# A change to a kernel

A Trainium2 kernel in Tile. Each change is traced through the code before it is run; then its result is given, and at the end why.

## The inputs

From the reference program:

~~~python
D_MODEL = 1024
BATCH = 1
SEQ = 128
DEPTH = 2
DEC_BATCH = 1
DEC_SEQ = 512
PAST_LEN = 256
GRID_W = 64
HEAD_DIM = 64
MIX_WIDTH = D_MODEL
GROUP_W = MIX_WIDTH // 4
H_A = GROUP_W // HEAD_DIM
KV_A = 2
H_B = GROUP_W // HEAD_DIM
KV_B = 2
WINDOW = 128
ATT_BLOCK = 128
ROPE_BASE = 10000.0
W_C = GROUP_W
C_BLOCKS = 4
C_BLOCK_W = W_C // C_BLOCKS
CONV_W = 4
CONV_PAD_L = 2
LRU_C = 8.0
H_D = GROUP_W // HEAD_DIM
RET_CHUNK = 128
D_FF = 2816
N_MOD = 9
EPS = 1e-6
NEG_INF = -1e30
IN_SPLITS = (H_A * HEAD_DIM, KV_A * HEAD_DIM, KV_A * HEAD_DIM,
             H_B * HEAD_DIM, KV_B * HEAD_DIM, KV_B * HEAD_DIM,
             W_C, W_C,
             GROUP_W, GROUP_W, GROUP_W, GROUP_W)
IN_WIDTH = sum(IN_SPLITS)
kernel_name = 'hybrid_prefix_diffusion_step'
_first_inputs = setup_inputs
_narrow_inputs = setup_inputs
~~~

The reference program's inputs, by name, type and shape:

~~~text
x_prompt: float32 [1, 128, 1024]
x_sample: float32 [1, 512, 1024]
cache_a_k: float32 [1, 2, 256, 2, 64]
cache_a_v: float32 [1, 2, 256, 2, 64]
cache_b_k: float32 [1, 2, 256, 2, 64]
cache_b_v: float32 [1, 2, 256, 2, 64]
state_c: float32 [1, 2, 2, 256]
state_d: float32 [1, 2, 2, 4, 64, 64]
c: float32 [1, 1024]
c_ctx: float32 [1024]
norm1_g: float32 [2, 1024]
norm2_g: float32 [2, 1024]
norm3_g: float32 [2, 1024]
w_mod: float32 [2, 1024, 9216]
b_mod: float32 [2, 9216]
ffn1_wg: float32 [2, 1024, 2816]
ffn1_wu: float32 [2, 1024, 2816]
ffn1_wd: float32 [2, 2816, 1024]
ffn2_wg: float32 [2, 1024, 2816]
ffn2_wu: float32 [2, 1024, 2816]
ffn2_wd: float32 [2, 2816, 1024]
w_in: float32 [2, 1024, 2560]
w_out: float32 [2, 1024, 1024]
a_qn: float32 [2, 64]
a_kn: float32 [2, 64]
a_sink: float32 [2, 4]
b_qn: float32 [2, 64]
b_kn: float32 [2, 64]
c_conv_w: float32 [2, 4, 256]
c_conv_b: float32 [2, 256]
c_wa: float32 [2, 2, 4, 64, 64]
c_ba: float32 [2, 2, 256]
c_wx: float32 [2, 2, 4, 64, 64]
c_bx: float32 [2, 2, 256]
c_lambda: float32 [2, 2, 256]
d_theta: float32 [2, 2, 4]
d_norm_g: float32 [2, 256]
~~~

## The kernel

This version passes the check below. Parts that the changes do not touch are left out, as marked.

~~~python
import concourse.bass as bass
import concourse.tile as tile
from concourse import mybir
F32 = mybir.dt.float32
F32R = mybir.dt.float32r
BF = mybir.dt.bfloat16
AF = mybir.ActivationFunctionType
OP = mybir.AluOpType
AX = mybir.AxisListType.X
L = 2
T = 640
CTX = 128
KC = 8
FF = 22
PARTS = ((0, 4), (4, 8), (8, 12), (12, 16), (16, 19), (19, 22))
PLAIN = ((5, 4), (4, 3))
ONPOOL = (1, 1)
SUMS = (2, 1)
CONSTS = 4
NMOD = ((48, 40), (40, 0))
AHEAD = 2
DEEP = 7
TICKS = (3.0, 0.3, 0.8, 1.0)
HALF = ((320, 640), (0, 320))
EPS = 1e-6
SLOT = 648
NSLOT = 41
NTHIN = 14
NALT = 5
NWIDE = 15
NLAST = (6, 3)
LEAD = 1
APART = (0, 6, 7)
SUM_AT = 50
BC_AT = 80
SUM1 = 1
BC1 = 4
ORDER = (
    "CaCCCCvLvrLarvvvLLLbsLvpLrprbrssrqsrsrLsptrsLpppqLp|!sputpLsptcqpcmccpMmqMmmcqtMmMmmqmMMmmqMqMcmcqMm"
    "MuqmmqqccMMMmmmucMmMnnnuNcNNnnNnMNnnMNNmMncNncnnNNcnnNnNmnNNNMnNnNNnMccnMNNN",) * L
def segs(a, b):
    out = []
    if a < CTX:
        out.append((a, min(b, CTX), 1))
    if b > CTX:
        out.append((max(a, CTX), b, 0))
    return out
def trunk(tc, A, O):
    nc = tc.nc
    V, S, G, PE, D = nc.vector, nc.scalar, nc.gpsimd, nc.tensor, nc.sync
    from contextlib import ExitStack, nullcontext
    with ExitStack() as es:
        cp = es.enter_context(tc.tile_pool(name="const", bufs=1))
        lp = es.enter_context(tc.tile_pool(name="layer", bufs=1))
        wp = es.enter_context(tc.tile_pool(name="work", bufs=NSLOT))
        pp = es.enter_context(tc.tile_pool(name="wide", bufs=NWIDE))
        sm = es.enter_context(tc.tile_pool(name="small", bufs=4))
        psum = {}
        def banks(two, one):
            if psum:
                psum["cm"].__exit__(None, None, None)
            psum["cm"] = tc.tile_pool(name="psum", bufs=1, space=bass.MemoryType.PSUM, reuse_waits="tile")
            psum.update(pool=psum["cm"].__enter__(), two=two, one=one)
        banks(3, 2)
        alt = {}
        def other():
            if alt:
                alt["cm"].__exit__(None, None, None)
            alt["cm"] = tc.tile_pool(name="alt", bufs=1, reuse_waits="tile")
            alt.update(pool=alt["cm"].__enter__(), n=0)
        def slot(name, dt=F32, w=SLOT):
            return wp.tile([128, w], dt, tag="w", name=name)
        def thin(name, w):
            return alt["pool"].tile([128, w], F32, tag="t", name=name, bufs=NTHIN)
        def tslot(name):
            alt["n"] += 1
            if alt["n"] > NALT:
                return slot(name, F32R, T)
            return alt["pool"].tile([128, T], F32R, tag="T", name=name, bufs=NALT)
        def wide(name, w=1024, dt=F32):
            return pp.tile([128, w], dt, tag="wide", name=name)
        def small(name, w, p=128):
            return sm.tile([p, w], F32, tag=name, name=name)
        def psS(name):
            return psum["pool"].tile([128, 1024], F32, tag="S", name=name, bufs=psum["two"])
        def psM(name):
            return psum["pool"].tile([128, 512], F32, tag="M", name=name, bufs=psum["one"])
        def load(name, w, src=None, dt=F32, pool=None, p=128):
            t = (pool or cp).tile([p, w], dt, name=name, tag=name)
            D.dma_start(out=t, in_=A[name] if src is None else src)
            return t
        def bcast(name, w, off=0, pool=None, tag=None):
            t = (pool or cp).tile([128, w], F32, name=tag or name, tag=tag or name)
            src = A[name]
            D.dma_start(out=t, in_=bass.AP(tensor=src.tensor, offset=src.offset + off, ap=[[0, 128], [1, w]]))
            return t
# ... lines 97 to 100 left out
        x = [cp.tile([128, T], F32, name=f"x{d}") for d in range(KC)]
# ... lines 102 to 107 left out
        ng32 = cp.tile([128, L * 24], F32, name="ng32")
        nb1 = cp.tile([128, KC], F32, name="nb1")
        ones = cp.tile([128, 1], F32, name="ones")
        V.memset(ones, 1.0)
        neghalf = cp.tile([128, 16], F32, name="neghalf")
# ... lines 113 to 117 left out
        tiles = {}
        fetched = {}
        def fetch(upto):
            while state["raw"] <= min(upto, len(raws) - 1):
                i = state["raw"]
                ap, n = raws[i]
                raw = wide("raw")
                dst = raw[:, :n]
                if len(ap.shape) == 3:
                    dst = dst.rearrange("p (a b) -> p a b", a=ap.shape[1])
                elif len(ap.shape) == 4:
                    dst = dst.rearrange("p (a b c) -> p a b c", a=ap.shape[1], b=ap.shape[2])
                D.dma_start(out=dst, in_=ap)
                tiles[i] = raw
                state["raw"] += 1
        def parts(src, n):
            if n <= 512:
                t = wide("wp", dt=F32R)
                hi, lo = t[:, :n], t[:, 512:512 + n]
            else:
                hi, lo = wide("whi", dt=F32R)[:, :n], wide("wlo", dt=F32R)[:, :n]
            def go():
                S.activation(hi, src, AF.Copy)
                V.tensor_sub(lo, src, hi.bitcast(F32))
            if state["hold"] is None:
                go()
            else:
                state["hold"].append(go)
            return hi, lo
        def take(ahead=2, deep=0):
            i = state["taken"]
            state["taken"] += 1
            while state["ready"] <= min(i + ahead, len(items) - 1):
                r, make = items[state["ready"]]
                fetch(r)
                fetched[state["ready"]] = make()
                state["ready"] += 1
            fetch(items[min(i + ahead + deep, len(items) - 1)][0])
            return fetched.pop(i)
        def plain(ap, n):
            raws.append((ap, n))
            r = len(raws) - 1
            items.append((r, lambda: parts(tiles.pop(r)[:, :n], n)))
        def halved(ap, n):
            raws.append((ap, 2 * n))
            r = len(raws) - 1
            items.append((r, lambda: parts(tiles[r][:, :n], n)))
            items.append((r, lambda: parts(tiles.pop(r)[:, n:2 * n], n)))
        def seven(gate, up):
            raws.append((gate, 1024))
            raws.append((up, 1024))
            r = len(raws) - 1
            st = {}
            def a11():
                st["g"] = tiles.pop(r - 1)
                return parts(st["g"][:, :512], 512)
            def s1():
                st["u"] = u = tiles.pop(r)
                st["s"] = wide("ws")
                V.tensor_add(st["s"][:, :512], u[:, :512], u[:, 512:])
                return parts(st["s"][:, :512], 512)
            def s2():
                V.tensor_sub(st["s"][:, 512:], st["s"][:, :512], st["g"][:, :512])
                return parts(st["s"][:, 512:], 512)
            def s4():
                st["s4"] = wide("ws")
                V.tensor_sub(st["s4"][:, :512], st["g"][:, 512:], st["s"][:, 512:])
                return parts(st["s4"][:, :512], 512)
            def s3():
                V.tensor_sub(st["s4"][:, 512:], st["g"][:, :512], st["u"][:, :512])
                return parts(st["s4"][:, 512:], 512)
            items.append((r - 1, a11))
            for make in (s1, s2, s4, s3, lambda: parts(st["g"][:, 512:], 512), lambda: parts(st["u"][:, 512:], 512)):
                items.append((r, make))
        def plan():
# ... lines 193 to 211 left out
        def ffn_units(l, w):
            for k0, k1 in PARTS:
                for f in range(k0, k1):
                    gu = [A["wgu"][l, w, f, i] for i in range(2)]
                    if f < PLAIN[l][w]:
                        for ap in gu:
                            plain(ap, 1024)
                    else:
                        seven(*gu)
                n = (k1 - k0) * 128
                for d in range(0, KC, 2):
                    halved(A["wd"][l, w, d:d + 2, :, k0 * 128:k1 * 128].rearrange("d p n -> p d n"), n)
        plan()
        def mm3(out, wh, wl, xh, xl, first, last, more=False):
            PE.matmul(out, wh, xh, start=first, stop=False, skip_group_check=more)
            PE.matmul(out, wh, xl, start=False, stop=False, skip_group_check=more)
            mark["pe"] = PE.matmul(out, wl, xh, start=False, stop=last, skip_group_check=more)
        def split(src, name, w=T):
            h = slot(name + "h", F32R, w)
            l = slot(name + "l", F32R, w)
            S.activation(h, src, AF.Copy)
            V.tensor_sub(l, src, h.bitcast(F32))
            return h, l
# ... lines 235 to 237 left out
        def mod_step(n=1):
            while n > 0 and modpos["i"] < len(modq):
                modq[modpos["i"]]()
                modpos["i"] += 1
                n -= 1
        def mod_until(key):
            while key not in modt:
                mod_step()
        cond = {}
        def load_cond():
            for c in range(2):
                t = wide("cond", 1024)
                src = A["cond"]
                D.dma_start(out=t, in_=bass.AP(tensor=src.tensor, offset=src.offset + c * 1024, ap=[[0, 128], [1, 1024]]))
                S.activation(t, t, AF.Silu)
                cond[c] = t
        def mod_row(l, g, k, c):
            if (l, g) not in modraw:
                modraw[(l, g)] = sm.tile([128, 2, KC], F32, tag="modraw", name="modraw", bufs=3)
            if c == 0:
                modraw["w"] = wide("wm")
                D.dma_start(out=modraw["w"], in_=A["wmod"][l, g * 8 + k])
            junk = slot("junk", BF, 1024)
            V.scalar_tensor_tensor(junk, modraw["w"], 1.0, cond[c], OP.mult, OP.mult,
                                   accum_out=modraw[(l, g)][:, c, k:k + 1])
        def mod_tick(l, g, k, c):
            def go():
                mod_row(l, g, k, c)
                if k == KC - 1 and c == 1:
                    mod_post(l, g, 0, KC)
            return go
        early = {}
        def after_start(n=""):
            st = ExitStack()
            for m in ("dma", "act" + n, "dve" + n):
                st.enter_context(tc.issue_after(mark[m].ins))
            return st
        def mod_load(k):
            early[k] = []
            for g in range(2):
                for i in range(2):
                    w = slot("wm", F32, 512)
                    mark["dma"] = D.dma_start(out=w, in_=A["wm0"][g * 8 + k, :, 512 * i:512 * i + 512])
                    early[k].append(w)
        def mod_first(k):
            p = psM("mod")
            for g in range(2):
                for i in range(2):
                    w = early[k][2 * g + i]
                    for q in range(4):
                        PE.matmul(p[32 * q:32 * q + 32, g * 128:g * 128 + 128], cs[:, 128 * i + 32 * q:128 * i + 32 * q + 32],
                                  w[:, q * 128:q * 128 + 128], start=i == 0, stop=i == 1)
            row = slot("mrow", F32, 256)
# ... lines 291 to 297 left out
        def mod_post(l, g, k0, k1, raw=None):
            if k0 == 0:
                modfin[(l, g)] = cp.tile([128, 2, KC], F32, name=f"mod{g}", tag=f"mod{g}", bufs=1)
# ... lines 301 to 328 left out
        def sumsq(d, a, b, apart):
            sq = nst.setdefault("sq", {})
            if d in apart and d not in sq:
                sq[d] = slot("sq", F32, T)
            if d in apart:
                S.activation(sq[d][:, a:b], x[d][:, a:b], AF.Square)
            else:
                t = slot("sqt", F32, T)
                S.activation(t[:, a:b], x[d][:, a:b], AF.Square)
                mark["sum"] = V.tensor_add(sq[0][:, a:b], sq[0][:, a:b], t[:, a:b])
# ... lines 339 to 352 left out
        def norm_bcast(half, p=None):
            r = nst[half]
            p = psM("nbc") if p is None else p
            for j in range(4):
                PE.transpose(p[:, 80 * j:80 * j + 80], r[:80, j:j + 1].to_broadcast([80, 128]), idn[:80, :80])
            nst[("b", half)] = p
        def norm_t(half, k, sc, t=None):
            a, b = HALF[half]
            p = nst[("b", half)]
            t = slot("nt", F32, T) if t is None else t
            for s0, s1, c in segs(a, b):
                V.scalar_tensor_tensor(t[:, s0:s1], x[k][:, s0:s1], sc[:, c, k:k + 1], p[:, s0 - a:s1 - a],
                                       OP.mult, OP.mult)
            return t
        def norm_h(half, k, h, t, sh, keep=False):
            a, b = HALF[half]
            if k not in h:
# ... lines 370 to 402 left out
        def quarters(h, q):
            for j, t4 in enumerate(q["t4"]):
                th, tl = h[j]
                S.activation(th[:, 320:], t4[:, 320:], AF.Copy)
                V.tensor_sub(tl[:, 320:], t4[:, 320:], th[:, 320:].bitcast(F32))
            one, two = slice(0, 320), slice(320, 640)
            cut = lambda t, c: (t[0][:, c], t[1][:, c])
            return {"11": [cut(h[j], one) for j in range(4)], "21": [cut(h[j + 4], one) for j in range(4)],
                    "22": [cut(h[j + 4], two) for j in range(4)], "t1": [cut(q["t12"][j], one) for j in range(4)],
                    "t2": [cut(q["t12"][j], two) for j in range(4)], "t4": [cut(h[j], two) for j in range(4)],
                    "t3": [cut(q["t3"][j // 2], (one, two)[j % 2]) for j in range(4)]}
        def gemm(out, unit, xs, a, b, off=0, nk=KC, ks=None, base=0):
            wh, wl = unit
            for k in range(nk) if ks is None else ks:
                w0 = off + k * 128
                xh, xl = xs[k]
                mm3(out[:, a - base:b - base], wh[:, w0:w0 + 128], wl[:, w0:w0 + 128], xh[:, a:b], xl[:, a:b], k == 0, k == nk - 1)
# ... lines 420 to 480 left out
        def ffn(l, w, nxt, nmod):
# ... lines 482 to 486 left out
            def tick(kind):
                acc[0] += TICKS[kind]
                if not cond or nmod == 0:
                    return
                if acc[1] is None:
                    acc[1] = acc[0] - TICKS[kind]
                    acc.append(modpos["i"])
                want = acc[2] + int(2 * nmod * min(1.0, (acc[0] - acc[1]) / (total - acc[1]) + 1e-9))
                mod_step(want - modpos["i"])
# ... lines 496 to 499 left out
            def strassen(q):
                X = psS("x")[:, :320]
                Y = psM("y")[:, :320]
                Z = psM("z")[:, :320]
# ... lines 504 to 533 left out
            for pi, (k0, k1) in enumerate(PARTS):
# ... lines 535 to 576 left out
                for _ in down(KC, 1, k1 - k0, hid, range(k0, k1), gate, end and nxt, n=NLAST[0]):
                    if not end:
                        tick(2)
        def down(nd, per, nk, xs, ks, gate, final=False, halves=False, n=0):
            def evac(d, pv, a, b, base=0):
                for s0, s1, c in segs(a, b):
                    V.scalar_tensor_tensor(x[d][:, s0:s1], pv[:, s0 - base:s1 - base], gate[:, c, d:d + 1], x[d][:, s0:s1],
                                           OP.mult, OP.add)
                if final:
                    sumsq(d, a, b, APART)
# ... lines 587 to 626 left out
        C = {}
        def mixer_consts():
# ... lines 629 to 631 left out
            idb = cp.tile([128, 128], BF, name="idb")
# ... lines 633 to 637 left out
            negsink = cp.tile([128, L * 4], F32, name="negsink")
            V.tensor_scalar(negsink, sink, -1.0, None, OP.mult)
            stc = cp.tile([128, L, 2, 2], F32, name="stc")
            temps = wide("temps")
            used = [0]
            def tiny(name, w):
                if name in ("lru_n", "lru_p", "lg", "nlg", "kdec", "dgain8"):
                    return cp.tile([128, w], F32, name=name)
                used[0] += w
                return temps[:, used[0] - w:used[0]]
            def atanh2(z, w, nm):
                z2 = tiny(nm + "z2", w)
                V.tensor_mul(z2, z, z)
                r = tiny(nm + "r", w)
                V.memset(r, 2.0 / 17.0)
                for k in range(7, -1, -1):
                    V.tensor_mul(r, r, z2)
                    V.tensor_scalar(r, r, 2.0 / (2 * k + 1), None, OP.add)
                V.tensor_mul(r, r, z)
                return r
# ... lines 658 to 721 left out
        def mixers(l):
            rcos, rsin, masks, idb, blk2, ccol, sink, negsink, stc, lru_n, lru_p, lg, nlg, kdec, dgain8 = [C[n] for n in "rcos rsin masks idb blk2 ccol sink negsink stc lru_n lru_p lg nlg kdec dgain8".split()]
            cc = ccol
            CW = lambda j, c: cc[:, l * 10 + c * 5 + j:l * 10 + c * 5 + j + 1]
            o1 = 10 * L
            BA = lambda d, c: cc[:, o1 + l * 4 + d * 2 + c:o1 + l * 4 + d * 2 + c + 1]
            o2 = 14 * L
            BX = lambda d, c: cc[:, o2 + l * 4 + d * 2 + c:o2 + l * 4 + d * 2 + c + 1]
# ... lines 730 to 732 left out
            DG = lambda c: dgain8[:, l * 2 + c:l * 2 + c + 1]
            SN = lambda d, c: lru_n[:, l * 4 + d * 2 + c:l * 4 + d * 2 + c + 1]
# ... lines 735 to 737 left out
            s0 = lp.tile([128, 2, 2, 64], F32, name="s0")
# ... lines 739 to 747 left out
            def tchunk(name):
                u = take()
                v = psS(name)[:, 192:832]
                for a, b in HALF:
                    gemm(v, u, h, a, b)
                return v
            ys = []
            def conv(v, c):
                xp = slot("xp")
                G.memset(xp[:, 0:2], 0.0)
                G.memset(xp[:, 130:133], 0.0)
                G.memset(xp[:, 645:646], 0.0)
                S.activation(xp[:, 2:130], v[:, 0:128], AF.Copy)
                S.activation(xp[:, 133:645], v[:, 128:640], AF.Copy)
                y = slot("y")
                V.tensor_scalar(y[:, :643], xp[:, 2:645], CW(2, c), CW(4, c), OP.mult, OP.add)
                for j in (0, 1, 3):
                    V.scalar_tensor_tensor(y[:, :643], xp[:, j:j + 643], CW(j, c), y[:, :643], OP.mult, OP.add)
                ys.append(y)
            conv(vcx, 0)
            act = {}
            def gates(c):
                y = ys[c]
                out = []
                for d in range(2):
                    for ax in range(2):
                        p = psS("gate")[:, 190:833]
                        wgt = wg[:, (d * 2 + ax) * 2 + c, :]
                        PE.matmul(p[:, 0:322], wgt, y[:, 0:322], start=True, stop=True)
                        PE.matmul(p[:, 322:643], wgt, y[:, 322:643], start=True, stop=True)
                        t = slot("ri")
                        act["sig"] = S.activation(t[:, :643], p, AF.Sigmoid, bias=BA(d, c) if ax == 0 else BX(d, c))
                        out.append(t)
                return out
            def gelu_in(v):
                x2 = slot("x2", F32, T)
                cy = slot("cy", F32, T)
                S.activation(x2, v, AF.Square)
                S.activation(cy, v, AF.Copy)
                V.tensor_scalar(x2, x2, 0.044715, 1.0, OP.mult, OP.add)
                G.tensor_mul(x2, x2, cy)
                return x2, cy
            cys, gts = [], []
            def branch():
                conv(tchunk("cx"), 1)
                yield
                for c in range(2):
                    cys.append(gelu_in(tchunk("cy")))
                    yield
                    gts.append(gates(c))
                    yield
            def behind(name):
                return tc.issue_after(act[name].ins) if name in act else nullcontext()
            def lru():
                hs = {}
# ... lines 803 to 825 left out
                for c in range(2):
                    for d in range(2):
                        r, i, a = hs[c, d]
                        G.tensor_mul(i[:, :643], i[:, :643], r[:, :643])
                        if d == 0:
                            V.tensor_tensor_scan(r[:, 0:128], a[:, 0:128], i[:, 0:128], 0.0, OP.mult, OP.add)
                            V.tensor_tensor_scan(r[:, 131:643], a[:, 131:643], i[:, 131:643], H0(d, c), OP.mult, OP.add)
                            V.tensor_copy(stc[:, l, 0, c:c + 1], r[:, 127:128])
                        else:
                            for s0_, s1_, ini in ((0, 128, 0.0), (131, 643, H0(d, c))):
                                V.tensor_tensor_scan(r[:, s0_:s1_][:, ::-1], a[:, s0_:s1_][:, ::-1],
# ... lines 837 to 844 left out
                    V.scalar_tensor_tensor(g[:, 128:640], g[:, 128:640], 0.5, rf[:, 131:643], OP.mult, OP.mult)
                    mixed[4 + c] = split(g, "mx")
                    yield
            qT, kT, qd, kc, dvn = {}, {}, {}, {}, {}
            def dproj(c):
# ... lines 850 to 854 left out
                for d in range(2):
                    t = slot("ed", F32, 512)
                    with behind("sqrt" if "sqrt" in act else "sig"):
                        act["tanh"] = S.activation(t, t1, AF.Exp, scale=lg[:, 12 * l + 8 + d * 2 + c:12 * l + 8 + d * 2 + c + 1])
                    e.append(t)
                qT[c] = split(v, "dq")
                V.tensor_mul(e[0], e[0], v[:, 128:640])
                t = slot("qdb", F32, 512)
# ... lines 863 to 866 left out
                kh, kl = slot("dkh", F32R, T), slot("dkl", F32R, T)
                S.activation(kh, v, AF.Copy, scale=0.125)
                V.scalar_tensor_tensor(kl, v, 0.125, kh.bitcast(F32), OP.mult, OP.subtract)
                kT[c] = (kh, kl)
                kc[c] = thin("kc", 128)
                S.activation(kc[c], v[:, 0:128], AF.Copy, scale=0.125)
                yield
            def dvalues():
                us = [take(2), take(1)]
                for c in range(2):
                    dvn[c] = slot("dvn", F32, T)
                yield
                for b in range(5):
                    p = nat_block(us, b, 4, 256)
                    for c in range(2):
                        S.activation(dvn[c][:, b * 128:b * 128 + 128], p[:, c * 128:c * 128 + 128], AF.Copy)
                    yield
            def nat_block(us, b, kper, n):
                p = psM("nat")
                for k in range(KC):
                    wh, wl = us[k // kper]
                    w0 = (k % kper) * n
                    hh, hl = h[k]
                    t0 = b * 128
                    PE.matmul(p[:, :n], hh[:, t0:t0 + 128], wh[:, w0:w0 + n], start=k == 0, stop=False)
                    PE.matmul(p[:, :n], hl[:, t0:t0 + 128], wh[:, w0:w0 + n], start=False, stop=False)
                    PE.matmul(p[:, :n], hh[:, t0:t0 + 128], wl[:, w0:w0 + n], start=False, stop=k == KC - 1)
                return p
            def retention(c):
                tts = []
                rel = wide("rel", 896)
                D.dma_start(out=rel, in_=A["rel"])
                for hh in range(2):
                    hd = 2 * c + hh
                    t = wide("tt", 896)
                    lf = lg[:, 12 * l + hd:12 * l + hd + 1]
                    nb = nlg[:, 12 * l + 4 + hd:12 * l + 4 + hd + 1]
# ... lines 904 to 912 left out
                for d in range(2):
                    for hh in range(2):
                        r0 = hh * 64
                        PE.matmul(o[r0:r0 + 64, :], s0[r0:r0 + 64, d, c, :], qd[c][d][r0:r0 + 64, :],
                                  start=d == 0, stop=False)
                kh, kl = kT[c]
                qh, ql = qT[c]
                def scores(j):
                    p = psS("rs")
                    for hh in range(2):
                        r0 = slice(hh * 64, hh * 64 + 64)
                        ks = slice(128 + j * 128, 256 + j * 128)
                        mm3(p[:, hh * 512:hh * 512 + 512], kh[r0, ks], kl[r0, ks], qh[r0, 128:640], ql[r0, 128:640],
                            True, True)
                    pm = []
                    for hh in range(2):
                        t = slot("pm", F32, 512)
                        V.tensor_mul(t, p[:, hh * 512:hh * 512 + 512], tts[hh][:, 384 - 128 * j:896 - 128 * j])
                        pm.append(t)
                    return pm
                def pv(j, pm):
                    for hh in range(2):
                        PE.matmul(o[hh * 64:hh * 64 + 64, :], dv(j + 1)[:, hh * 64:hh * 64 + 64],
                                  pm[hh], start=False, stop=j == 3)
                pm = scores(0)
                yield
# ... lines 939 to 944 left out
                for hh in range(2):
                    r0 = slice(hh * 64, hh * 64 + 64)
                    mm3(p[:, hh * 512:hh * 512 + 128], kh[r0, 0:128], kl[r0, 0:128], qh[r0, 0:128], ql[r0, 0:128],
                        True, True)
                pmc = thin("pmc", 256)
                for hh in range(2):
                    V.tensor_mul(pmc[:, hh * 128:hh * 128 + 128], p[:, hh * 512:hh * 512 + 128], tts[hh][:, 384:512])
                pv(3, pm)
                ob = slot("ro", F32, T)
                S.activation(ob[:, 128:640], o, AF.Copy)
                yield
                oc = psM("roc")
                for hh in range(2):
                    PE.matmul(oc[hh * 64:hh * 64 + 64, :128], dv(0)[:, hh * 64:hh * 64 + 64],
                              pmc[:, hh * 128:hh * 128 + 128], start=True, stop=True)
                S.activation(ob[:, 0:128], oc[:, :128], AF.Copy)
                sq = slot("rsq", F32, T)
                S.activation(sq, ob, AF.Square)
                pk = psM("kt")
                PE.transpose(pk[:, :128], kc[c], idn)
                kd = thin("kd", 256)
                for d in range(2):
                    for hh in range(2):
                        V.tensor_scalar(kd[:, (d * 2 + hh) * 64:(d * 2 + hh) * 64 + 64], pk[:, hh * 64:hh * 64 + 64],
                                        kdec[:, 8 * l + d * 4 + 2 * c + hh:8 * l + d * 4 + 2 * c + hh + 1], None, OP.mult)
                yield
                pst = psM("st")
                for d in range(2):
                    for hh in range(2):
                        i = d * 2 + hh
                        PE.matmul(pst[:64, i * 64:i * 64 + 64], kd[:, i * 64:i * 64 + 64],
                                  dv(0)[:, hh * 64:hh * 64 + 64], start=True, stop=True)
                so = thin("so", 256)
                S.activation(so[:64], pst[:64, :256], AF.Copy)
                D.dma_start(out=O["std"][l, c], in_=so[:64])
                pn = psM("rn")
                for b in range(5):
                    PE.matmul(pn[:, 2 * b:2 * b + 2], sq[:, b * 128:b * 128 + 128], blk2, start=True, stop=True)
                ss = small("rss", 10)
                V.tensor_scalar(ss, pn[:, :10], 64.0 * EPS, None, OP.add)
                rr = small("rrr", 10)
                G.tensor_tensor(rr, ss, neghalf[:, :10], op=OP.pow)
                yield
                pb = psS("rb")
                for b in range(5):
                    for hh in range(2):
                        PE.matmul(pb[hh * 64:hh * 64 + 64, b * 128:b * 128 + 128],
                                  rr[:, 2 * b + hh:2 * b + hh + 1].to_broadcast([128, 64]), idn, start=True, stop=True)
                V.scalar_tensor_tensor(ob, ob, DG(c), pb[:, :640], OP.mult, OP.mult)
                G.tensor_mul(ob, ob, sg[c])
                mixed[6 + c] = split(ob, "mx")
                yield
            att = {}
            def qkv(m):
                gain = slot("gain", F32, 384)
                gsrc = A["gain"]
                D.dma_start(out=gain, in_=bass.AP(tensor=gsrc.tensor, offset=gsrc.offset + l * 768 + m * 384,
                                                  ap=[[0, 128], [1, 384]]))
                V.tensor_scalar(gain, gain, 8.0, None, OP.mult)
                vn = slot("vn", F32, T)
                qk = [slot("qkh", F32R, T) for _ in range(3)], [slot("qkl", F32R, T) for _ in range(3)]
                att[m] = (qk, vn)
                ready = trs.setdefault(m, [])
                def tr(tiles, blocks, chunks):
                    for i_, c in enumerate(chunks):
                        p = psM("tr")
                        t0, n = blocks[0] * 128, len(blocks) * 128
                        for i, b in enumerate(blocks):
                            PE.transpose(p[:, i * 128:i * 128 + 128], tiles[b][:, i_ * 128:i_ * 128 + 128], idn)
                        S.activation(qk[0][c][:, t0:t0 + n], p[:, :n], AF.Copy)
                        V.tensor_sub(qk[1][c][:, t0:t0 + n], p[:, :n], qk[0][c][:, t0:t0 + n].bitcast(F32))
                for pas in range(2):
                    nh, chunks, g0 = ((2, (2,), 256), (4, (0, 1), 0))[pas]
                    nw = nh * 64
                    us = [take(2), take(1)]
                    yield
                    tiles = {}
                    for b in range(5):
                        p = nat_block(us, b, 4, 256)
                        sq = thin("qsq", 256)
                        q = thin("q", 256)
                        S.activation(q[:, :nw], p[:, :nw], AF.Copy)
                        S.activation(sq[:, :nw], p[:, :nw], AF.Square)
                        if pas == 0:
                            S.activation(vn[:, b * 128:b * 128 + 128], p[:, 128:256], AF.Copy)
                        ss = small("qss", 4)
                        V.tensor_reduce(ss[:, :nh], sq[:, :nw].rearrange("p (h d) -> p h d", h=nh), AX, OP.add)
                        V.tensor_scalar(ss[:, :nh], ss[:, :nh], 64.0 * EPS, None, OP.add)
                        rr = small("qrr", 4)
                        G.tensor_tensor(rr[:, :nh], ss[:, :nh], neghalf[:, :nh], op=OP.pow)
                        q3 = q[:, :nw].rearrange("p (h d) -> p h d", h=nh)
                        V.tensor_mul(q3, q3,
                                     rr[:, :nh].unsqueeze(2).to_broadcast([128, nh, 64]))
                        G.tensor_mul(q[:, :nw], q[:, :nw], gain[:, g0:g0 + nw])
                        if b == 0:
                            if pas == 0:
                                D.dma_start(out=O["kv"][l, 2 * m], in_=q[:, 0:128])
                                D.dma_start(out=O["kv"][l, 2 * m + 1], in_=vn[:, 0:128])
                        else:
                            n = b - 1
                            r = thin("r", 256)
                            r4 = r[:, :nw].rearrange("p (h a d) -> p h a d", h=nh, a=4)
                            q4 = q[:, :nw].rearrange("p (h a d) -> p h a d", h=nh, a=4)
                            sn = rsin[:, n * 64:n * 64 + 64].rearrange("p (a d) -> p a d", a=4)
                            for a in range(2):
                                V.tensor_mul(r4[:, :, a::2, :], q4[:, :, 1 - a::2, :],
                                             sn[:, None, a::2, :].to_broadcast([128, nh, 2, 16]))
                            cs = rcos[:, None, n * 64:n * 64 + 64].to_broadcast([128, nh, 64])
                            G.tensor_mul(q3, q3, cs)
                            V.tensor_add(q[:, :nw], q[:, :nw], r[:, :nw])
                        tiles[b] = q
                        if b == 0:
                            ready.append(lambda t=tiles, c=chunks: tr(t, (0,), c))
                        if b == 4:
                            ready.append(lambda t=tiles, c=chunks: tr(t, (1, 2, 3, 4), c))
                        yield
            trs = {}
            def qktr(m):
                for i in range(4):
                    trs[m][i]()
                    yield
            cache = {}
            def load_cache():
                ck = slot("ck", F32, 512)
                D.dma_start(out=ck, in_=A["ck"][l])
                cv = slot("cv", F32, 512)
                D.dma_start(out=cv, in_=A["cv"][l])
                cache["k"], cache["v"] = split(ck, "ck", 512), cv
            def attention(m):
                (qkh, qkl), vn = att[m]
                (ckh, ckl), cv = cache["k"], cache["v"]
                for g in range(2):
                    if (2 * m + g) not in mixed:
                        mixed[2 * m + g] = (slot("mxh", F32R, T), slot("mxl", F32R, T))
                items = []
                for b in range(5):
                    for g in range(2):
                        for kv in range(2):
                            items.append((b, g, kv))
                def scores(b, g, kv):
                    r = slice(kv * 64, kv * 64 + 64)
                    qh, ql = qkh[g][r, b * 128:b * 128 + 128], qkl[g][r, b * 128:b * 128 + 128]
                    p = psS("sc")
                    if b == 0:
                        mm3(p[:, 512:640], qh, ql, qkh[2][r, 0:128], qkl[2][r, 0:128], True, True)
                        lo, hi = 512, 640
                        vs = [vn[:, 0:128]]
                    else:
                        n = b - 1
                        mm3(p[:, 256:512], qh, ql, ckh[r, m * 256:m * 256 + 256], ckl[r, m * 256:m * 256 + 256], True, True)
                        n0, n1 = (max(0, n - 1), min(4, n + 2)) if m == 0 else (0, 4)
                        w = (n1 - n0) * 128
                        k0 = 128 + n0 * 128
                        band = [(n - 1, 0), (n + 1, 1)] if m == 0 else []
                        band = [(j, i) for j, i in band if n0 <= j < n1]
                        mm3(p[:, 512:512 + w], qh, ql, qkh[2][r, k0:k0 + w], qkl[2][r, k0:k0 + w], True, not band)
                        for e, (j, i) in enumerate(band):
                            c0 = 512 + (j - n0) * 128
                            PE.matmul(p[:, c0:c0 + 128], idb, masks[:, i * 128:i * 128 + 128], start=False,
                                      stop=e == len(band) - 1)
                        lo, hi = 256, 512 + w
                        vs = [cv[:, m * 256 + i * 128:m * 256 + i * 128 + 128] for i in range(2)]
                        vs += [vn[:, 128 + j * 128:256 + j * 128] for j in range(n0, n1)]
                    w = hi - lo
                    mx = small("mx", 1)
                    V.tensor_reduce(mx, p[:, lo:hi], AX, OP.max)
                    nm = small("nm", 1)
                    if m == 0:
                        si = l * 4 + g * 2 + kv
                        V.tensor_scalar(nm, mx, -0.125, negsink[:, si:si + 1], OP.mult, OP.min)
                    else:
                        V.tensor_scalar(nm, mx, -0.125, None, OP.mult)
                    P = wide("P", 768)
                    sums = small("sum", 1)
                    S.activation(P[:, :w], p[:, lo:hi], AF.Exp, bias=nm, scale=0.125, accum_out=sums)
                    if m == 0:
                        es_ = small("esink", 1)
                        S.activation(es_, sink[:, si:si + 1], AF.Exp, bias=nm)
                        V.tensor_add(sums, sums, es_)
                    rc = small("rc", 1)
                    V.reciprocal(rc, sums)
                    V.tensor_scalar(P[:, :w], P[:, :w], rc, None, OP.mult)
                    return P, w, vs
                def trans(P, w):
                    t = wide("PT", 768)
                    h = (w // 128 + 1) // 2 * 128
                    for a0, a1 in ((0, h), (h, w)):
                        if a1 > a0:
                            p = psM("pt")
                            for c0 in range(a0, a1, 128):
                                PE.transpose(p[:, c0 - a0:c0 - a0 + 128], P[:, c0:c0 + 128], idn)
                            S.activation(t[:, a0:a1], p[:, :a1 - a0], AF.Copy)
                    return t
                def pv(b, g, pts, vs):
                    o = psM("ao")
                    nb = len(vs)
                    for i in range(nb):
                        for kv in range(2):
                            PE.matmul(o[kv * 64:kv * 64 + 64, :128], vs[i][:, kv * 64:kv * 64 + 64],
                                      pts[kv][:, i * 128:i * 128 + 128], start=i == 0, stop=i == nb - 1)
                    mh, ml = mixed[2 * m + g]
                    t0 = b * 128
                    S.activation(mh[:, t0:t0 + 128], o[:, :128], AF.Copy)
                    V.tensor_sub(ml[:, t0:t0 + 128], o[:, :128], mh[:, t0:t0 + 128].bitcast(F32))
                q = []
                def ahead():
                    for it in items:
                        q.append(scores(*it))
                        yield
                def behind():
                    pts = {}
                    ready = None
                    for b, g, kv in items:
                        P, w, vs = q.pop(0)
                        pts[kv] = trans(P, w)
                        if ready:
                            pv(*ready)
                            ready = None
                        if kv == 1:
                            ready = (b, g, (pts[0], pts[1]), vs)
                            pts = {}
# ... lines 1166 to 1170 left out
            def att_step(m, i):
                if m not in attm:
                    attm[m] = attention(m)
                yield from attm[m][i]
            mod_until((l, 5))
            g2 = modt[(l, 5)]
            streams = {"C": branch(), "L": lru(), "a": dproj(0), "b": dproj(1), "v": dvalues(),
                       "r": retention(0), "s": retention(1), "p": qkv(0), "q": qkv(1), "t": qktr(0), "u": qktr(1),
                       "m": att_step(0, 0), "M": att_step(0, 1), "n": att_step(1, 0), "N": att_step(1, 1),
                       "c": down(KC, 2, 4, mixed, (4, 5, 6, 7), g2, halves=True)}
            for t in ORDER[l]:
                if t == "!":
                    load_cache()
                elif t == "|":
                    banks(2, 4)
                else:
                    next(streams[t])
            for g in streams.values():
                assert next(g, None) is None
            banks(3, 2)
            for _ in down(KC, 2, 4, mixed, (0, 1, 2, 3), g2, True, n=NLAST[1]):
                pass
        mod_load(0)
# ... lines 1194 to 1202 left out
        for half in range(2):
            norm_bcast(half)
            a, b = HALF[half]
            S.activation(nb[:, a:b], nst[("b", half)][:, :b - a], AF.Copy)
            nst[("b", half)] = nb[:, a:b]
        for l in range(L):
            ffn(l, 0, True, NMOD[l][0])
            mod_until((l, 4))
            mod_until((l, 3))
# ... lines 1212 to 1217 left out
        D.dma_start(out=O["stc"], in_=C["stc"])
        alt["cm"].__exit__(None, None, None)
        psum["cm"].__exit__(None, None, None)
def _layout(inp):
# ... lines 1222 to 1234 left out
    def cols(w):
        l, k, n = w.shape
        return w.reshape(l, 8, 128, n // 128, 128).transpose(0, 3, 2, 1, 4).reshape(l, n // 128, 128, 1024)
# ... lines 1238 to 1244 left out
    def dn(w):
        return w.reshape(L, 22, 128, 8, 128).transpose(0, 3, 2, 1, 4).reshape(L, 8, 128, 22 * 128)
# ... lines 1247 to 1253 left out
    def nat(cols_, kper):
        m = w[:, :, cols_]
        n = m.shape[-1]
        return m.reshape(L, 8 // kper, kper, 128, n).transpose(0, 1, 3, 2, 4).reshape(L, 8 // kper, 128, kper * n)
# ... lines 1258 to 1263 left out
    wo = wo[:, rows].reshape(L, 8, 128, 8, 128)
    for nm, ks, per in (("wocd", (4, 5, 6, 7), 2), ("woab", (0, 1, 2, 3), 2)):
        v = wo[:, list(ks)].reshape(L, len(ks), 128, 8 // per, per, 128)
        a[nm] = asc(v.transpose(0, 3, 2, 4, 1, 5).reshape(L, 8 // per, 128, 1024))
    half = 32
    inv = (1.0 / (np.float32(10000.0) ** (np.arange(0, half, 2, dtype=f) / f(half)))).astype(f)
    row = np.repeat(np.arange(8), 64).astype(f)
    col = np.tile(np.arange(64), 8).astype(f)
    cs, sn = np.zeros((512, 64), f), np.zeros((512, 64), f)
    for i, pos in enumerate((row, col)):
        ang = (pos[:, None] * inv[None, :]).astype(f)
        c_, s_ = np.cos(ang).astype(f), np.sin(ang).astype(f)
# ... lines 1276 to 1290 left out
    def pc(v):
        return v.reshape(-1, 128).T
# ... lines 1293 to 1302 left out
        cl.append(np.repeat(th[l].reshape(4, 2), 64, axis=1).T)
    a["theta"] = asc(np.concatenate(cl, 1))
    wg = np.zeros((L, 128, 2, 2, 2, 128), f)
    for i, nm in enumerate(("c_wa", "c_wx")):
        v = g[nm].reshape(L, 2, 2, 2, 64, 64)
        for b in range(2):
# ... lines 1309 to 1312 left out
    a["gain"] = asc(np.stack([np.concatenate([np.tile(g[p + "_qn"], (1, 4)), np.tile(g[p + "_kn"], (1, 2))], 1)
                              for p in "ab"], 1).reshape(-1))
    a["ck"] = asc(np.stack([g[n][0].reshape(L, 256, 128).transpose(0, 2, 1) for n in ("cache_a_k", "cache_b_k")], 2)
                  .reshape(L, 128, 512))
    a["cv"] = asc(np.stack([g[n][0].reshape(L, 2, 128, 128).transpose(0, 2, 1, 3) for n in ("cache_a_v", "cache_b_v")], 2)
                  .reshape(L, 128, 512))
    return a
_OUTS = {"y": (8, 128, 640), "kv": (L, 4, 128, 128), "stc": (128, L, 2, 2), "std": (L, 2, 64, 256)}
def kernel(**inputs):
# ... lines 1322 to 1324 left out
    arrays = {"in_" + k: v for k, v in _layout(inputs).items()}
    nc = _bacc.Bacc("TRN2", target_bir_lowering=False, num_devices=1)
    A = {k[3:]: nc.dram_tensor(k, v.shape, mybir.dt.from_np(v.dtype), kind="ExternalInput").ap()
         for k, v in arrays.items()}
    O = {k: nc.dram_tensor("out_" + k, s, F32, kind="ExternalOutput").ap() for k, s in _OUTS.items()}
# ... lines 1330 to 1332 left out
    y = r["out_y"].reshape(1024, 640).T
    kv = r["out_kv"]
    cache = [np.ascontiguousarray(kv[:, i].reshape(1, L, 128, 2, 64)) for i in range(4)]
    stc = np.ascontiguousarray(r["out_stc"].transpose(1, 2, 3, 0).reshape(1, L, 2, 256))
    std = r["out_std"].reshape(L, 2, 64, 2, 2, 64).transpose(0, 3, 1, 4, 2, 5)
    std = np.ascontiguousarray(std.reshape(1, L, 2, 4, 64, 64))
    return (np.ascontiguousarray(y[:128])[None], np.ascontiguousarray(y[128:])[None], cache[0], cache[1],
            cache[2], cache[3], stc, std)
~~~

## The check

Each version is built for the chip and then run in the instruction-level simulator with its race detector on. The run must end, and the outputs must be finite and agree with the reference within bounds. A version can fail by a data race, a semaphore race, a deadlock, NaN or inf, wrong values, a read of memory that it has not written, or a refusal by the build. The simulator fills memory that was never written with NaN and refuses most reads of bytes that still belong to an earlier tile. Tile gives a tile its slot at its first write; tiles of one tag take their slots in the order in which the code first writes them, while other ready work may be reordered; a deadlock over slots is found when the kernel is built.

## Change 1, to the kernel above

~~~diff
--- before.py
+++ after.py
@@ -22,6 +22,7 @@
 DEEP = 7
 TICKS = (3.0, 0.3, 0.8, 1.0)
 HALF = ((320, 640), (0, 320))
+ROWS = (slice(0, 64), slice(64, 128))
 EPS = 1e-6
 SLOT = 648
 NSLOT = 41
@@ -36,8 +37,8 @@
 SUM1 = 1
 BC1 = 4
 ORDER = (
-    "CaCCCCvLvrLarvvvLLLbsLvpLrprbrssrqsrsrLsptrsLpppqLp|!sputpLsptcqpcmccpMmqMmmcqtMmMmmqmMMmmqMqMcmcqMm"
-    "MuqmmqqccMMMmmmucMmMnnnuNcNNnnNnMNnnMNNmMncNncnnNNcnnNnNmnNNNMnNnNNnMccnMNNN",) * L
+    "CaCCCCvLvrLarvvvLLLbsLvpLrprbrssrqsrsrLsptrsLpppqLp|spqtpqLsptqpqpqtq!mqmqmqMmqMmuMmcMmMmuMmMmcMmuMm"
+    "cMmMmuMmMmcMmMmcMmMmcMnMncMMnNncNnNncNnNncNnNncNnNncNnNncNnNncNnNncNnNncNNNN",) * L
 def segs(a, b):
     out = []
     if a < CTX:
@@ -1002,17 +1003,29 @@
                                                   ap=[[0, 128], [1, 384]]))
                 V.tensor_scalar(gain, gain, 8.0, None, OP.mult)
                 vn = slot("vn", F32, T)
-                qk = [slot("qkh", F32R, T) for _ in range(3)], [slot("qkl", F32R, T) for _ in range(3)]
-                att[m] = (qk, vn)
+                qs, ks = [], []
+                att[m] = (qs, ks, vn)
                 ready = trs.setdefault(m, [])
                 def tr(tiles, blocks, chunks):
-                    for i_, c in enumerate(chunks):
+                    t0, n = blocks[0] * 128, len(blocks) * 128
+                    c = slice(t0, t0 + n)
+                    if len(chunks) == 1 and not ks:
+                        ks.extend((slot("kkh", F32R, T), slot("kkl", F32R, T)) for _ in ROWS)
+                    if len(chunks) == 2 and not qs:
+                        qs.extend([slot("q2", F32R, T) for _ in ROWS] for _ in range(2))
+                    for i_ in range(2):
                         p = psM("tr")
-                        t0, n = blocks[0] * 128, len(blocks) * 128
                         for i, b in enumerate(blocks):
                             PE.transpose(p[:, i * 128:i * 128 + 128], tiles[b][:, i_ * 128:i_ * 128 + 128], idn)
-                        S.activation(qk[0][c][:, t0:t0 + n], p[:, :n], AF.Copy)
-                        V.tensor_sub(qk[1][c][:, t0:t0 + n], p[:, :n], qk[0][c][:, t0:t0 + n].bitcast(F32))
+                        if len(chunks) == 1:
+                            hi, lo = ks[i_]
+                            S.activation(hi[:, c], p[:, :n], AF.Copy)
+                            V.tensor_sub(lo[:, c], p[:, :n], hi[:, c].bitcast(F32))
+                        else:
+                            for kv in range(2):
+                                t, r, o = qs[i_][kv], ROWS[kv], ROWS[1 - kv]
+                                S.activation(t[r, c], p[r, :n], AF.Copy)
+                                V.tensor_sub(t[o, c], p[r, :n], t[r, c].bitcast(F32))
                 for pas in range(2):
                     nh, chunks, g0 = ((2, (2,), 256), (4, (0, 1), 0))[pas]
                     nw = nh * 64
@@ -1051,7 +1064,18 @@
                                              sn[:, None, a::2, :].to_broadcast([128, nh, 2, 16]))
                             cs = rcos[:, None, n * 64:n * 64 + 64].to_broadcast([128, nh, 64])
                             G.tensor_mul(q3, q3, cs)
-                            V.tensor_add(q[:, :nw], q[:, :nw], r[:, :nw])
+                            if pas == 1:
+                                V.tensor_add(q, q, r)
+                        if pas == 0:
+                            twice = thin("qq", 256)
+                            q4, r4 = (t[:, :128].rearrange("p (h d) -> p h d", h=2)[:, :, None, :].to_broadcast([128, 2, 2, 64])
+                                      for t in (q, q if b == 0 else r))
+                            out = twice.rearrange("p (h c d) -> p h c d", h=2, c=2)
+                            if b == 0:
+                                S.activation(out, q4, AF.Copy)
+                            else:
+                                V.tensor_add(out, q4, r4)
+                            q = twice
                         tiles[b] = q
                         if b == 0:
                             ready.append(lambda t=tiles, c=chunks: tr(t, (0,), c))
@@ -1065,14 +1089,18 @@
                     yield
             cache = {}
             def load_cache():
-                ck = slot("ck", F32, 512)
-                D.dma_start(out=ck, in_=A["ck"][l])
+                cache["k"] = []
+                for kv in range(2):
+                    ck = wide("ck", 512)
+                    for r in ROWS:
+                        D.dma_start(out=ck[r], in_=A["ck"][l][ROWS[kv]])
+                    cache["k"].append(parts(ck, 512))
                 cv = slot("cv", F32, 512)
                 D.dma_start(out=cv, in_=A["cv"][l])
-                cache["k"], cache["v"] = split(ck, "ck", 512), cv
+                cache["v"] = cv
             def attention(m):
-                (qkh, qkl), vn = att[m]
-                (ckh, ckl), cv = cache["k"], cache["v"]
+                qs, ks, vn = att[m]
+                cv = cache["v"]
                 for g in range(2):
                     if (2 * m + g) not in mixed:
                         mixed[2 * m + g] = (slot("mxh", F32R, T), slot("mxl", F32R, T))
@@ -1082,22 +1110,24 @@
                         for kv in range(2):
                             items.append((b, g, kv))
                 def scores(b, g, kv):
-                    r = slice(kv * 64, kv * 64 + 64)
-                    qh, ql = qkh[g][r, b * 128:b * 128 + 128], qkl[g][r, b * 128:b * 128 + 128]
+                    q2 = qs[g][kv][:, b * 128:b * 128 + 128]
+                    def mm2(out, keys, c, last=True):
+                        PE.matmul(out, q2, keys[0][:, c], start=True, stop=False)
+                        PE.matmul(out, q2, keys[1][:, c], start=False, stop=last)
                     p = psS("sc")
                     if b == 0:
-                        mm3(p[:, 512:640], qh, ql, qkh[2][r, 0:128], qkl[2][r, 0:128], True, True)
+                        mm2(p[:, 512:640], ks[kv], slice(0, 128))
                         lo, hi = 512, 640
                         vs = [vn[:, 0:128]]
                     else:
                         n = b - 1
-                        mm3(p[:, 256:512], qh, ql, ckh[r, m * 256:m * 256 + 256], ckl[r, m * 256:m * 256 + 256], True, True)
+                        mm2(p[:, 256:512], cache["k"][kv], slice(m * 256, m * 256 + 256))
                         n0, n1 = (max(0, n - 1), min(4, n + 2)) if m == 0 else (0, 4)
                         w = (n1 - n0) * 128
                         k0 = 128 + n0 * 128
                         band = [(n - 1, 0), (n + 1, 1)] if m == 0 else []
                         band = [(j, i) for j, i in band if n0 <= j < n1]
-                        mm3(p[:, 512:512 + w], qh, ql, qkh[2][r, k0:k0 + w], qkl[2][r, k0:k0 + w], True, not band)
+                        mm2(p[:, 512:512 + w], ks[kv], slice(k0, k0 + w), not band)
                         for e, (j, i) in enumerate(band):
                             c0 = 512 + (j - n0) * 128
                             PE.matmul(p[:, c0:c0 + 128], idb, masks[:, i * 128:i * 128 + 128], start=False,
~~~

### Trace

1. The diff, in order.
- `ROWS` names partitions 0:64 and 64:128.
- `ORDER` is rewritten after `|`: the load `!` moves later, and `q`, `t`, `u`, `m`, `M`, `n`, `N`, `c` are regrouped.
- `qkv` holds lists `qs, ks`. `tr` makes 4 key tiles (`kkh`, `kkl` per kv) and 4 query tiles (`q2`), tag `w`, where there were 6 tiles.
- In pass 0 a thin tile `qq` (tag `t`) receives each key head twice. In pass 1 the add runs on the whole of `q`.
- `load_cache` loads `ck` twice into `wide` tiles and splits them with `parts`. `cv` stays in tag `w`.
- `scores` uses two 128-row matmuls, `mm2`, instead of three 64-row ones.

2. Does the algebra hold? Q tile for kv=0: rows 0:64 get `t[r, c]` = qhi, rows 64:128 get `t[o, c]` = `p[r]` − qhi = qlo. For kv=1 the halves swap. Keys hold the same head in both halves, so the order of halves does not matter. `q2`·khi gives qhi·khi + qlo·khi, and `q2`·klo gives qhi·klo + qlo·klo. The sum is the full product, with one small term more than `mm3`. The values agree.

3. Do the key tiles hold the right head twice? `twice` is viewed `(h c d)` with h=2, c=2, d=64, from `q4` whose c step is 0. Columns 0:128 are head 0 twice and 128:256 head 1 twice. `tr` transposes columns `i_*128` for `i_` 0 and 1 into `ks[i_]`. All 256 columns are written before the read. At b=0 the generator picks `q` for both views, so the unbound `r` is never evaluated, and ScalarE copies. At b=1..4, `r` has 128 columns from the two `tensor_mul` trips, exactly what `r4` reads. The `kv` output DMA reads the old `q` before `q = twice`. Pass 1 has `nw` = 256, so `V.tensor_add(q, q, r)` covers written columns only. Closed.

4. Are the shifted operands legal? `V.tensor_sub(t[o, c], p[r, :n], t[r, c].bitcast(F32))` has both inputs on the same 64 partitions and its output on the others. It has one PSUM input and one SBUF input. The Trainium skill's VectorE page restricts two SBUF inputs in different quadrants; its held model takes the output's start as a separate condition that only delays. Starts are 0 and 64, output is a 4-byte F32R in SBUF. The read of `t[r, c]` follows the ScalarE write of the same bytes, so Tile inserts the wait. Legal on these lines.

5. Are whole q and key tiles written before `scores`? `tr((0,))` writes columns 0:128 and `tr((1,2,3,4))` writes 128:640, both halves each. Count the streams: `p` reaches 12 calls; `t` fires once in the prefix, then after p8/q3 (pass 0 blocks 1..4, appended by p6), after p10 (pass 1 block 0, appended by p8), and after p12 (blocks 1..4). All four precede the first `m`. `q` reaches 12 before the first `u`; the four `u` come before the first `n`. No empty list is indexed.

6. Does a stream run out or a pop find nothing? After `!`: `m` three times, then one `M` per `m`, to m20 and M17; then M18..M21. `n` counts 2, 2, then 8 blocks of 2, giving 20; `N` counts 1 + 16 + 4 = 21. `c` counts 16. `ahead` yields 20 times and stays in front of `behind`. The end of `behind` is left out, but its 21 matches the old string's 21 `N`; the old `c` count is also 16. Closed as far as printed.

7. Do weights still match `take()`? The second `take` pair of qkv(1) now comes before all `c`, where formerly some `c` preceded it. `plan` decides the item order and its lines are left out, so nothing can be concluded there; no printed line fixes the old order.

8. Cache keys: `A["ck"][l]` has rows kv*64+d and columns m*256+t. Both halves of `ck` get `ROWS[kv]`, so all 128 rows are written. `parts(ck, 512)` puts hi at 0:512 and lo at 512:1024 of one wide tile; `slice(m*256, m*256+256)` stays inside. `go()` runs at once when `state["hold"]` is None. The setters of `hold` are not printed; the printed mixer lines show none.

9. Thin slots, 14. Held long: after p6 four `qq`; q2 makes 5, p8 6, q3 7; t2 frees four. At p12 the held set is 4 + 5 = 9; t4 leaves 5. Before q12 it is 9; q12 adds `q`, `qsq`, `r`: 12. At q3: 6 held plus `q`, `qsq`, `r`, `qq` is 10, plus `kc[1]` 11. Below 14 throughout the printed uses.

10. Slots of tag `w`, 41. At q12, if `h` takes 16: mixed 4..7 8, `vn` 2, ks0 4, qs0 4, `cv` 1, `gain` 1, so 36. Mixed 0 is written first at M3, after the last read of `h`. At the last `s` call the old order held 3 cache tiles, 2 of the first `t` and 2 of the early `u`; the new holds 4 key tiles. In the prefix two more are held after the first `t`, beside retention and lru tiles whose full set is not printed, so that total cannot be formed.

11. Wide slots, 15. At q12: two units of two tiles 4, the next unit 2, cache 2, P three and PT one: 12, and 14 if two `cond` tiles live on. After q12 four go. Later P and PT together peak at six; the old order ran `m` and `n` together with about seven P outstanding. The two cache tiles are paid for by the shorter lead.

12. PSUM in `scores`: 256:512 lies in the first bank of `p`, 512: in the second, at most 512 columns. `start=True` opens each bank's group once, so per the Trainium skill's PSUM page neither clears the other's bits. With a band, `last` is False and the mask matmuls accumulate with `start=False`. With 128 rows all of K is defined data (step 5). Closed.

13. Weighing: values, first writes, stream counts and the slot totals that can be formed all close. What remains is a slot deadlock in the prefix or a `plan` order not matching `ORDER`, neither visible. The riskiest new access is the cross-half write `t[o, c]`, closed by the same-partition inputs and by `tr` covering both halves before `scores`. The forecast is that the version passes.

Verdict before the run: it passes the check (chance of passing: 76 in 100).

### Result

The version passed the check.

## Why change 1 passed

A near version deadlocked:

~~~text
DeadlockException: Deadlock detected!
Tile mxl_7185 (needed by I-7474, InstTensorTensor from kernel.py::1178) is waiting for a slot of tag 'w' of pool 'work' (bufs=41); all of that tag's slots are held by cv_7057, gain_6486, hh_5335, hh_5341, hh_5347, hh_5353, hh_5359, hh_5365, hh_5371, hh_5375, hl_5336, hl_5342, hl_5348, hl_5354, hl_5360, hl_5366, hl_5372, hl_5376, kkh_6618, kkh_6620, kkh_7204, kkh_7206, kkl_6619, kkl_6621, kkl_7205, kkl_7207, mxh_6557, mxh_6643, mxh_6967, mxh_6984, mxh_7184, mxl_6558, mxl_6644, mxl_6968, mxl_6985, q2_7029, q2_7030, q2_7031, q2_7032, vn_6285, vn_6489.
[cut]
~~~

From that version to this one:

~~~diff
--- before.py
+++ after.py
@@ -38,6 +38,6 @@
 BC1 = 4
 ORDER = (
-    "CaCCCCvLvrLarvvvLLLbsLvpLrprbrssrqsrsrLsptrsLpppqLp|sptpLspt!cqpcmuccpMmqMmmcqtMmMmmqmMMmmqMqMcmcqMm"
-    "MuqmmqqccMMMmmmucMmMnnnuNcNNnnNnMNnnMNNmMncNncnnNNcnnNnNmnNNNMnNnNNnMccnMNNN",) * L
+    "CaCCCCvLvrLarvvvLLLbsLvpLrprbrssrqsrsrLsptrsLpppqLp|spqtpqLsptqpqpqtq!mqmqmqMmqMmuMmcMmMmuMmMmcMmuMm"
+    "cMmMmuMmMmcMmMmcMmMmcMnMncMMnNncNnNncNnNncNnNncNnNncNnNncNnNncNnNncNnNncNNNN",) * L
 def segs(a, b):
     out = []
~~~

The easiest place to break was tag `w`, 41 slots. In the passing order `q` makes its twelfth call after the first `M`, and only then come the first `u` and the third `M`. At the twelfth `q` the listed tiles are `hh`/`hl` 16, mixed 4..7 8, `vn` 2, `kk` 4, `q2` 4, `cv` 1, `gain` 1: 36. `nat_block` in that call reads `h` last among the printed users, so its 16 slots can return before `u` writes four more key tiles and `pv` writes `mxh`, `mxl`.

The near version differs only in `ORDER`: its first `u` stands before the first `M`, and its third `M` comes after only five `q` calls. Its message lists those 36 plus `kkh_7204`, `kkl_7205`, `kkh_7206`, `kkl_7207` (40) and `mxh_7184` (41). `mxl_7185`, needed by I-7474 (by its kind the `V.tensor_sub(ml[...` in `pv`), is the 42nd. The message lists all 16 `h` tiles as held, and of the seven `q` calls still to come in code order six read them.

The rule comes from the message and the stated check: a tile takes its slot at its first write, in code order within a tag, and the build finds the cycle.

The trace in hindsight. Step 10 decided it: 36 slots at the twelfth `q`, and "Mixed 0 is written first at M3, after the last read of `h`"; step 5 supplies "`q` reaches 12 before the first `u`". The message confirms each term of the 36.

Step 11 is false in "about seven P outstanding": counting `m`+`n` against `M`+`N` in the old order peaks at six, as at m18, M15, n3.

Step 9 is false in "plus `kc[1]` 11": the transpose that reads `kc[1]` last among the printed lines is in the seventh `s` call, in the prefix, before q3. The count there is ten plus what `so` still holds, so its conclusion of fewer than 14 stands.

Step 7 rested on the left-out `plan`, step 6 partly on the left-out tail of `behind`, step 8 on unseen setters of `hold`, step 10's prefix total on unprinted tiles. The pass settles the prefix slots and the weight order for the simulator; the cross-half write on a chip is not run.

To carry over. When a reordering of interleaved streams accompanies more tiles per stream, add up the shared tag's live tiles at each first write, and check that the large old set, here `h`, has had its last read before the new tiles would bring that sum past the tag's slots.
